# Block with differential attention, gated linear recurrence and squared-ReLU feed-forward layer

A Trainium2 kernel in Tile, and a series of changes to it. Each change is traced through the code, then its result is given.

The kernel keeps most activations transposed (features on partitions, 512 tokens on the free axis) and does each large product as three float32r matmuls over hi and lo parts made by `split` or, for streamed weights, by `cast`. Two `Weights` streams, `wa` and `wb`, fetch 512-row by 256-column weight pieces by DMA, cast them on ScalarE and VectorE, and count four cast slots in `slots`. `attention` runs a step table in which logits, softmax, transpose, value product and head norm of different heads overlap, while generators such as `ga` fill TensorE through `fill_in`. The recurrence, the attention and recurrence projections, the output projection and the feed-forward layer follow, with one PSUM pool up to the end of `attention`, a second up to `y_rnn` and a third after it. Data dependencies and tile slots are ordered from the traced accesses, and `InOrder` also fixes the issue order within VectorE, ScalarE and GpSimd.

## The kernel

This version passes the check below.

~~~python
import math
from contextlib import ExitStack
import numpy as np
import concourse.bass as bass
import concourse.tile as tile
from concourse import mybir
from concourse.masks import make_identity
from concourse._compat import with_exitstack
F32 = mybir.dt.float32
F32R = mybir.dt.float32r
I32 = mybir.dt.int32
AF = mybir.ActivationFunctionType
ALU = mybir.AluOpType
AX = mybir.AxisListType
ORDER = mybir.DependencyInfo(mybir.DependencyClass.NoSync, mybir.DependencyReason.DATA)
P = 128
S = 512
DM = 1024
NT = S // P
KT = DM // P
NH = 8
DFF = 4096
EPS = 1e-6
LAMBDA_INIT = 0.8 - 0.6 * math.exp(0.0)
NBUCKET = 32
TW = 640
MASKED = -1e30
C_CW, C_CB, C_BA, C_BX, C_LM, C_QG, C_KG, C_SG, C_G1, C_G2 = 0, 32, 40, 48, 56, 64, 65, 66, 67, 75
NSM = 83
@with_exitstack
def tile_block(ctx: ExitStack, tc: tile.TileContext, x, w_in, w_rga, w_rgx, w_pa, w_pr, w_o,
               w_up, w_dn, rel_bias, smalls, lamv, onehot, out):
    nc = tc.nc
    cp = ctx.enter_context(tc.tile_pool(name="cp", bufs=1))
    dp = ctx.enter_context(tc.tile_pool(name="dp", bufs=1, space=bass.MemoryType.DRAM))
    wp = ctx.enter_context(tc.tile_pool(name="wp", bufs=3))
    hp = ctx.enter_context(tc.tile_pool(name="hp", bufs=1))
    sm = ctx.enter_context(tc.tile_pool(name="sm", bufs=4))
    es_ps = ExitStack()
    def psum_pool(name):
        es_ps.close()
        return es_ps.enter_context(tc.tile_pool(name=name, bufs=1, space=bass.MemoryType.PSUM, reuse_waits="tile"))
    pp = psum_pool("ppa")
    nb = {"acc": 3, "at": 5}
    last = {}
    class InOrder:
        def __init__(self, engine):
            self.engine = engine
        def __getattr__(self, op):
            f = getattr(self.engine, op)
            def go(*a, **k):
                ins = f(*a, **k)
                i = ins.ins if hasattr(ins, "ins") else ins
                if self.engine in last:
                    tc.add_manual_dep(i, last[self.engine], ORDER, reason="order")
                last[self.engine] = i.name
                return ins
            return go
    V, A, G, T = InOrder(nc.vector), InOrder(nc.scalar), InOrder(nc.gpsimd), nc.tensor
    def psum(tag):
        return pp.tile([P, 512], F32, tag=tag, name=tag, bufs=nb[tag])
    slots = [4]
    class Weights:
        def __init__(self, ahead, raws):
            self.reqs, self.raw, self.units = [], [], []
            self.pos, self.done, self.ahead, self.raws = 0, 0, ahead, raws
        def cols(self, w, c0, k0=0, n=KT):
            for k0 in range(k0, k0 + n, 4):
                self.reqs.append((w[k0 * P:(k0 + 4) * P, c0:c0 + 256], 4))
            return self
        def fetch(self):
            while len(self.raw) < min(len(self.reqs), len(self.units) + self.raws):
                src, a = self.reqs[len(self.raw)]
                raw = wp.tile([P, a, 1024 // a], F32, tag="wraw", name="wraw", bufs=2)
                nc.sync.dma_start(raw, src.rearrange("(k p) c -> p k c", p=P))
                self.raw.append(raw)
        def cast(self, pool=None):
            assert pool or slots[0] > 0
            slots[0] -= 0 if pool else 1
            self.fetch()
            n = len(self.units)
            raw, a = self.raw[n], self.reqs[n][1]
            hi, lo = ((pool or wp).tile([P, a, 1024 // a], F32R, tag=t, name=t, bufs=2 if pool else 4) for t in ("whi", "wlo"))
            A.copy(hi, raw)
            V.tensor_tensor(out=lo, in0=raw, in1=hi.bitcast(F32), op=ALU.subtract)
            self.raw[n] = None
            self.units.append((hi, lo))
            self.fetch()
        def pump(self):
            if slots[0] > 0 and len(self.units) < min(len(self.reqs), self.pos + self.ahead):
                self.cast()
        def get(self):
            if len(self.units) == self.pos:
                self.cast()
            self.pos += 1
            return self.units[self.pos - 1]
        def free(self):
            slots[0] += 1
    def mm3(o, l, r, first, last):
        T.matmul(o, l[0], r[0], start=first, stop=False)
        T.matmul(o, l[0], r[1], start=False, stop=False)
        T.matmul(o, l[1], r[0], start=False, stop=last)
    def split(hi, lo, src, scale=None):
        if scale is None:
            A.copy(hi, src)
            V.tensor_tensor(out=lo, in0=src, in1=hi.bitcast(F32), op=ALU.subtract)
        else:
            A.activation(hi, src, AF.Copy, scale=scale)
            V.scalar_tensor_tensor(out=lo, in0=src, scalar=scale, in1=hi.bitcast(F32), op0=ALU.mult, op1=ALU.subtract)
    def cols_proj(ws, acts, done, by_col=False, nu=2):
        kn = 4 * nu
        going.append(1)
        if by_col:
            us, ps = [ws.get() for _ in range(nu)], []
            for c in range(2):
                cs = slice(c * P, (c + 1) * P)
                ps.append(psum("acc"))
                for k in range(kn):
                    hi, lo = us[k // 4]
                    mm3(ps[c], (hi[:, k % 4, cs], lo[:, k % 4, cs]), acts(k), k == 0, k == kn - 1)
                    if k % 4 == 3:
                        if c == 1:
                            ws.free()
                        else:
                            ws.pump()
                        if c + k == kn:
                            done(ps)
                            going.pop()
                        yield 2.6
            return
        ps = [psum("acc"), psum("acc")]
        for u in range(nu):
            hi, lo = ws.get()
            for k in range(4):
                kk = 4 * u + k
                r = acts(kk)
                for c in range(2):
                    cs = slice(c * P, (c + 1) * P)
                    mm3(ps[c], (hi[:, k, cs], lo[:, k, cs]), r, kk == 0, kk == kn - 1)
                if k == 3:
                    ws.free()
                if kk == kn - 1:
                    done(ps)
                    going.pop()
                ws.pump()
                yield 1.3
    def run(g):
        for _ in g:
            pass
    owed, going = [0.0], []
    def fill_in(filler, amount):
        owed[0] += amount
        while owed[0] > 0:
            got = next(filler, None)
            if got is None:
                owed[0] = 0.0
                break
            owed[0] -= got
    def chain(*gs):
        for g in gs:
            yield from g
    ident = cp.tile([P, P], F32, name="ident")
    make_identity(nc, ident)
    ones = cp.tile([P, 1], F32, name="ones")
    G.memset(ones, 1.0)
    warm = cp.tile([P, 1], F32, name="warm")
    A.activation(warm, ones, AF.Tanh)
    mhalf = cp.tile([P, 16], F32, name="mhalf")
    G.memset(mhalf, -0.5)
    def rstd_of(dst, ss, n, width):
        t = sm.tile([P, width], F32, tag="ms", name="ms")
        V.tensor_scalar(out=t, in0=ss, scalar1=1.0 / n, scalar2=EPS, op0=ALU.mult, op1=ALU.add)
        G.tensor_tensor(out=dst, in0=t, in1=mhalf[:, :width], op=ALU.pow)
    hT = [hp.tile([P, KT, S], F32R, tag=f"hT{j}", name=f"hT{j}") for j in range(2)]
    smt = cp.tile([P, NSM], F32, name="smt")
    def h_act(k):
        return hT[0][:, k, :], hT[1][:, k, :]
    def h_tok(k, t):
        ts = slice(t * P, (t + 1) * P)
        return hT[0][:, k, ts], hT[1][:, k, ts]
    def tok_proj(bank, ws, t):
        b = bank[:, 256 * (t % 2):256 * (t % 2) + 256]
        for k in range(KT):
            w = ws[k // 4]
            mm3(b, h_tok(k, t), (w[0][:, k % 4, :], w[1][:, k % 4, :]), k == 0, k == KT - 1)
            if t == NT - 1 and k % 4 == 3:
                wa.free()
        wa.pump()
    OQ, OK_, OV, OX, OG, OGA, OGR = (j * DM for j in range(7))
    wa = Weights(2, 2)
    wa.cols(w_in, OGA + 512)
    for j in range(4):
        for o in (OQ, OK_, OV):
            wa.cols(w_in, o + 256 * j)
    wa.cols(w_in, OGA + 768)
    for j in range(4):
        wa.cols(w_in, OGR + 256 * j)
    for j in range(4):
        wa.cols(w_pa, 256 * j)
    wb = Weights(1, 1)
    for j in range(4):
        wb.cols(w_in, OX + 256 * j).cols(w_in, OG + 256 * j)
    for j in range(4):
        wb.cols(w_pr, 256 * j)
    for j in range(4):
        wb.cols(w_o, 256 * j)
    for ch in range(2):
        for j in range(8):
            wb.cols(w_up, 2048 * ch + 256 * j)
        for j in range(4):
            wb.cols(w_dn, 256 * j, 16 * ch, 16)
    R, aT, mT = [None] * KT, [None] * NH, [None] * KT
    tgr, tga = [None] * KT, [None] * KT
    es_act = ExitStack()
    actp = es_act.enter_context(tc.tile_pool(name="actp", bufs=16, side="right", reuse_waits="tile"))
    def unit(name, dt=F32R):
        return actp.tile([P, 2, S], dt, tag="unit", name=name)
    def gate_out(dst, j, ps, rb=None):
        u = unit("gate", F32)
        for c in range(2):
            src = ps[c]
            if rb is not None:
                src = u[:, c, :]
                V.tensor_tensor(out=src, in0=ps[c], in1=rb, op=ALU.mult)
            A.activation(u[:, c, :], src, AF.Tanh, scale=0.5)
            dst[2 * j + c] = u[:, c, :]
    with tc.tile_pool(name="p1", bufs=1) as p1:
        on = p1.tile([P, P], F32, name="on")
        G.memset(on, 1.0)
        zero = p1.tile([P, 256], F32R, name="zero")
        V.memset(zero.bitcast(F32), 0.0)
        pw = psum("acc")
        for n in range(16):
            T.matmul(pw[:, :256], zero[:, :P], zero, start=True, stop=True)
        ssq = p1.tile([P, S], F32, name="ssq")
        xT = p1.tile([P, KT, S], F32, name="xT")
        hu = [p1.tile([P, KT, S], F32R, name=f"hu{z}", tag=f"hu{z}") for z in range(2)]
        raws = [[(wp if u else p1).tile([P, 4, 256], F32, name="wraw", tag="wraw", bufs=2) for u in range(2)] for z in range(2)]
        pieces = ((0, 1), (1, 2), (2, 4), (4, 6), (6, 8))
        for k0, k1 in pieces:
            nc.sync.dma_start(xT[:, k0:k1, :], x[k0 * P:k1 * P, :].rearrange("(k p) s -> p k s", p=P))
            if k0 == 0:
                nc.sync.dma_start(smt, smalls)
            for z in range(2):
                nc.sync.dma_start(raws[z][k0 // 4][:, k0 % 4:(k1 - 1) % 4 + 1, :],
                                  w_in[k0 * P:k1 * P, OGA + 256 * z:OGA + 256 * z + 256].rearrange("(k p) c -> p k c", p=P))
        wa.fetch()
        ws = [[[wp.tile([P, 4, 256], F32R, tag=t, name=t, bufs=4) for t in ("whi", "wlo")] for u in range(2)] for z in range(2)]
        ps = [[psum("at"), psum("at")] for z in range(2)]
        for k0, k1 in pieces:
            u, kk = k0 // 4, slice(k0 % 4, (k1 - 1) % 4 + 1)
            for k in range(k0, k1):
                split(hu[0][:, k, :], hu[1][:, k, :], xT[:, k, :], smt[:, C_G1 + k:C_G1 + k + 1])
                if k == k0:
                    for z in range(2):
                        split(ws[z][u][0][:, kk, :], ws[z][u][1][:, kk, :], raws[z][u][:, kk, :])
            for k in range(k0, k1):
                sq = ssq if k == 0 else p1.tile([P, S], F32, tag="sq", name="sq", bufs=2)
                A.activation(sq, xT[:, k, :], AF.Square)
                if k:
                    G.tensor_tensor(out=ssq, in0=ssq, in1=sq, op=ALU.add)
        def two(k):
            for z in range(2):
                for c in range(2):
                    w = ws[z][k // 4]
                    cs = slice(c * P, (c + 1) * P)
                    mm3(ps[z][c], (w[0][:, k % 4, cs], w[1][:, k % 4, cs]), (hu[0][:, k, :], hu[1][:, k, :]), k == 0, k == KT - 1)
        for k in range(5):
            two(k)
        slots[0] = 2
        wa.cast()
        pr = psum("at")
        for t in range(NT):
            T.matmul(pr[:, t:t + 1], ssq[:, t * P:(t + 1) * P], ones, start=True, stop=True)
        rs = sm.tile([P, NT], F32, tag="rs4", name="rs4")
        rstd_of(rs, pr[:, :NT], DM, NT)
        dg = p1.tile([P, S], F32, name="dg", tag="sq", bufs=2)
        for t in range(NT):
            A.activation(dg[:, t * P:(t + 1) * P], ident, AF.Copy, scale=rs[:, t:t + 1])
        two(5)
        wa.cast()
        rb = p1.tile([P, S], F32, name="rb")
        gu = cols_proj(wa, lambda k: (hu[0][:, k, :], hu[1][:, k, :]), lambda ps: gate_out(tga, 2, ps, rb))
        pb = psum("acc")
        T.matmul(pb, on, dg, start=True, stop=True)
        V.tensor_copy(rb, pb)
        two(6)
        two(7)
        slots[0] += 2
        for k in range(KT + 1):
            if k < KT:
                (G if k % 3 == 1 else V).tensor_tensor(out=xT[:, k, :], in0=xT[:, k, :], in1=rb, op=ALU.mult)
            if k > 0:
                split(hT[0][:, k - 1, :], hT[1][:, k - 1, :], xT[:, k - 1, :], smt[:, C_G1 + k - 1:C_G1 + k])
                next(gu)
        wa.pump()
        for z in range(2):
            gate_out(tga, z, ps[z], rb)
    qg = cp.tile([P, 1], F32, name="qg")
    V.tensor_scalar(out=qg, in0=smt[:, C_QG:C_QG + 1], scalar1=0.125, scalar2=None, op0=ALU.mult)
    kg = smt[:, C_KG:C_KG + 1]
    sg = cp.tile([P, 1], F32, name="sg")
    V.tensor_scalar(out=sg, in0=smt[:, C_SG:C_SG + 1], scalar1=1.0 - LAMBDA_INIT, scalar2=None, op0=ALU.mult)
    hb = cp.tile([P, 16], F32, name="hb")
    V.tensor_scalar(out=hb, in0=smt[:, C_BA:C_BA + 16], scalar1=0.5, scalar2=None, op0=ALU.mult)
    lneg = cp.tile([P, 1], F32, name="lneg")
    sp = cp.tile([P, 2, KT], F32, name="sp")
    tdram = dp.tile([NH, TW], F32, name="tdram")
    trep = [dp.tile([1, P * TW], F32, name=f"trep{h}", tag=f"trep{h}") for h in range(NH)]
    rdram = dp.tile([NH, S], F32, name="rdram")
    es_at = ExitStack()
    wk = es_at.enter_context(tc.tile_pool(name="wk", bufs=1, reuse_waits="tile"))
    toep = [wk.tile([P, S], F32, tag=f"toep{h}", name=f"toep{h}") for h in range(NH)]
    PT = []
    for half in range(2):
        PT.append([wk.tile([P, 2 + 2 * half, 256], F32R, name=f"pt{half}{z}", tag=f"pt{half}{z}") for z in range(2)])
        for z in range(2):
            G.memset(PT[half][z][:, 1 + 2 * half, 0:P].bitcast(F32), 0.0)
    def work(name):
        return wk.tile([P, S], F32, tag="pe", name=name, bufs=5)
    def bias_table():
        parts = ((0, 512), (512, 128))
        ohs = []
        for c0, n in parts:
            o = work("oh")
            nc.sync.dma_start(o[:64, :n], onehot[:, c0:c0 + n])
            ohs.append(o)
        rb = sm.tile([64, 32], F32, name="rbt", tag="rbt", bufs=1)
        G.memset(rb, 0.0)
        G.memset(rb[32:33, :], MASKED)
        nc.sync.dma_start(rb[0:NBUCKET, 0:NH], rel_bias)
        yield
        for (c0, n), o in zip(parts, ohs):
            ps = psum("at")
            T.matmul(ps[:32, :n], rb, o[:64, :n], start=True, stop=True)
            tb = work("tb")
            V.tensor_copy(tb[:32, :n], ps[:32, :n])
            nc.sync.dma_start(tdram[:, c0:c0 + n], tb[:NH, :n])
        yield
        for h in range(NH):
            nc.sync.dma_start(trep[h].rearrange("o (r y) -> o r y", r=P),
                              tdram[h:h + 1, :].rearrange("h (o y) -> h o y", o=1).broadcast_to([1, P, TW]))
            yield
            t0 = trep[h][0:1, :]
            nc.sync.dma_start(toep[h], bass.AP(tensor=t0.tensor, offset=t0.offset + 127, ap=[[TW - 1, P], [1, S]]))
    def lam_diff(lt):
        lv = lt[:, :256].rearrange("p (a b c) -> p a b c", a=2, b=2)
        pv = lt[:, 256:384].rearrange("p (a c) -> p a c", a=2)
        V.tensor_tensor(out=pv, in0=lv[:, :, 0, :], in1=lv[:, :, 1, :], op=ALU.mult)
        t2 = lambda n: sm.tile([P, 2], F32, name=n, tag=n, bufs=1)
        ls, le = t2("ls"), t2("le")
        V.tensor_reduce(out=ls, in_=pv, axis=AX.X, op=ALU.add)
        A.activation(le, ls, AF.Exp)
        V.scalar_tensor_tensor(out=lneg, in0=le[:, 1:2], scalar=-LAMBDA_INIT, in1=le[:, 0:1], op0=ALU.add, op1=ALU.subtract)
    def softplus():
        lam = smt[:, C_LM:C_LM + KT]
        t8 = lambda n: sm.tile([P, KT], F32, name=n, tag=n, bufs=1)
        ab, e, den, s, s2, po, tmp, mx = (t8(n) for n in ("ab", "e", "den", "s", "s2", "po", "tmp", "mxl"))
        V.tensor_scalar(out=mx, in0=lam, scalar1=-1.0, scalar2=0.0, op0=ALU.mult, op1=ALU.max)
        V.memset(po, 1.0 / 17.0)
        A.activation(ab, lam, AF.Abs)
        A.activation(e, ab, AF.Exp, scale=-1.0)
        yield
        V.tensor_scalar(out=den, in0=e, scalar1=2.0, scalar2=None, op0=ALU.add)
        yield
        V.reciprocal(tmp, den)
        yield
        V.tensor_tensor(out=s, in0=e, in1=tmp, op=ALU.mult)
        yield
        V.tensor_tensor(out=s2, in0=s, in1=s, op=ALU.mult)
        yield
        for j in range(7, -1, -1):
            V.tensor_tensor(out=tmp, in0=po, in1=s2, op=ALU.mult)
            yield
            V.tensor_scalar(out=po, in0=tmp, scalar1=1.0 / (2 * j + 1), scalar2=None, op0=ALU.add)
            yield
        V.tensor_tensor(out=tmp, in0=po, in1=s, op=ALU.mult)
        yield
        V.scalar_tensor_tensor(out=den, in0=tmp, scalar=2.0, in1=mx, op0=ALU.mult, op1=ALU.add)
        yield
        V.tensor_scalar(out=sp[:, 0, :], in0=den, scalar1=-4.0, scalar2=None, op0=ALU.mult)
        V.tensor_scalar(out=sp[:, 1, :], in0=den, scalar1=2.0, scalar2=None, op0=ALU.mult)
        yield
    def qkv_pair(j, qk, v):
        def proj(o, bank):
            ws = [wa.get(), wa.get()]
            for t in range(NT):
                if t % 2 == 0:
                    bank.append(psum("acc"))
                tok_proj(bank[t // 2], ws, t)
                yield 2.6
        def normed_a(b, qn):
            n = wk.tile([P, S], F32, tag="qn", name="qn", bufs=4)
            A.activation(n, b, AF.Square)
            ss = sm.tile([P, 8], F32, tag="ss8", name="ss8")
            V.tensor_reduce(out=ss, in_=n.rearrange("p (g d) -> p g d", g=8), axis=AX.X, op=ALU.add)
            rs = sm.tile([P, 8], F32, tag="rs8", name="rs8")
            rstd_of(rs, ss, 64, 8)
            qn.append(n)
            return b, n, rs
        def normed_b(b, n, rs):
            V.tensor_tensor(out=n.rearrange("p (g d) -> p g d", g=8), in0=b.rearrange("p (g d) -> p g d", g=8),
                            in1=rs.rearrange("p (g o) -> p g o", o=1).broadcast_to([P, 8, 64]), op=ALU.mult)
        def turn(qi, qn, gsc, hh):
            ps = psum("at")
            for t in range(NT):
                c0 = 256 * (t % 2) + P * hh
                T.transpose(out=ps[:, t * P:(t + 1) * P], in_=qn[t // 2][:, c0:c0 + P], identity=ident)
            d = unit("qkT")
            split(d[:, 0, :], d[:, 1, :], ps, gsc)
            qk[hh, qi] = d
        banks = {o: [] for o in (OQ, OK_, OV)}
        qn = {o: [] for o in (OQ, OK_)}
        pend, half = [], []
        for o, qi, gsc in ((OQ, 0, qg), (OK_, 1, kg), (OV, None, None)):
            for t, cost in enumerate(proj(o, banks[o])):
                half.append(None)
                ready = half.pop(0) if len(half) > 2 else None
                if ready:
                    normed_b(*ready)
                if t % 2 == 1:
                    b = banks[o][t // 2]
                    if o != OV:
                        half[-1] = normed_a(b, qn[o])
                    else:
                        vt = wk.tile([P, 2, 2, 256], F32R, tag="v", name="v", bufs=4)
                        split(vt[:, 0], vt[:, 1], b.rearrange("p (t c) -> p t c", t=2))
                        v.append(vt)
                if pend and t >= 2:
                    turn(*pend.pop(0))
                    cost += 0.45
                yield cost
                if j == 0 and o == OV and t == 0:
                    lam_diff(lt)
                if j == 0 and o != OQ:
                    next(bt)
            if o != OV:
                pend = [(qi, qn[o], gsc, 0), (qi, qn[o], gsc, 1)]
    def attention(fills, qks, vs, pads):
        st = {}
        def place(s):
            return s // NT, s % NT
        def logits(s):
            h, i = place(s)
            qk = qks[h // 2]
            qT, kT = qk[h % 2, 0], qk[h % 2, 1]
            N = max(256, P * (i + 1))
            lg = [psum("at"), psum("at")]
            for a, (x0, y0) in enumerate(((0, 0), (0, 1), (1, 0))):
                for c in range(2):
                    r = slice(64 * c, 64 * c + 64)
                    T.matmul(lg[c][:, :N], qT[r, x0, i * P:(i + 1) * P], kT[r, y0, :N], start=a == 0, stop=a == 2)
            st[s] = lg
        def soft_a(s):
            h, i = place(s)
            n = P * (i + 1)
            lg = st[s]
            mx = sm.tile([P, 2], F32, tag="mx", name="mx")
            pe = [work("pe") for _ in range(2)]
            for c in range(2):
                V.tensor_tensor_reduce(out=pe[c][:, :n], in0=lg[c][:, :n], in1=toep[h][:, 384 - P * i:512], scale=1.0,
                                       scalar=-3e38, op0=ALU.add, op1=ALU.max, accum_out=mx[:, c:c + 1])
            nm = sm.tile([P, 2], F32, tag="nm", name="nm")
            V.tensor_scalar(out=nm, in0=mx, scalar1=-1.0, scalar2=None, op0=ALU.mult)
            sums = sm.tile([P, 2], F32, tag="sums", name="sums")
            for c in range(2):
                A.activation(pe[c][:, :n], pe[c][:, :n], AF.Exp, bias=nm[:, c:c + 1], accum_out=sums[:, c:c + 1])
            st[s] = pe, sums
        def soft_b(s):
            n = P * (s % NT + 1)
            pe, sums = st[s]
            rc = sm.tile([P, 2], F32, tag="rc", name="rc")
            V.reciprocal(rc, sums)
            r2 = sm.tile([P, 1], F32, tag="r2", name="r2")
            V.tensor_scalar(out=r2, in0=rc[:, 1:2], scalar1=lneg, scalar2=None, op0=ALU.mult)
            V.tensor_scalar(out=pe[0][:, :n], in0=pe[0][:, :n], scalar1=rc[:, 0:1], scalar2=None, op0=ALU.mult)
            V.scalar_tensor_tensor(out=pe[0][:, :n], in0=pe[1][:, :n], scalar=r2, in1=pe[0][:, :n], op0=ALU.mult, op1=ALU.add)
            st[s] = pe[0]
        def turn(s):
            i = s % NT
            tp = psum("at")
            for b in range(i + 1):
                T.transpose(out=tp[:, b * P:(b + 1) * P], in_=st[s][:, b * P:(b + 1) * P], identity=ident)
            tv = tp[:, :P * (i + 1)].rearrange("p (b q) -> p b q", b=i + 1)
            half, qs = i // 2, slice((i % 2) * P, (i % 2) * P + P)
            pt = PT[half]
            split(pt[0][:, :i + 1, qs], pt[1][:, :i + 1, qs], tv)
        def av(s):
            h, i = place(s)
            half = i // 2
            pt = PT[half]
            if half == 0:
                st["av", h] = psum("at")
            o = st["av", h]
            for k in range(i + 1):
                vt = vs[h // 2][k // 2]
                hh = h % 2
                mm3(o[:, 256 * half:256 * half + 256], (vt[:, 0, k % 2, P * hh:P * hh + P], vt[:, 1, k % 2, P * hh:P * hh + P]),
                    (pt[0][:, k, :], pt[1][:, k, :]), k == 0, k == i)
        def post_a(h):
            o = st["av", h]
            of = wk.tile([P, S], F32, tag="of", name="of", bufs=2)
            sq = wk.tile([P, S], F32, tag="osq", name="osq")
            A.copy(of, o)
            A.activation(sq, o, AF.Square)
            st["of", h] = of, sq
        def post_b(h):
            of, sq = st["of", h]
            ps = psum("at")
            for t in range(NT):
                T.matmul(ps[:, t:t + 1], sq[:, t * P:(t + 1) * P], ones, start=True, stop=True)
            rs = sm.tile([P, NT], F32, tag="rs4", name="rs4")
            rstd_of(rs, ps[:, :NT], P, NT)
            G.dma_start(rdram[h, :].rearrange("(t p) -> p t", p=P), rs)
        def post_c(h):
            rb_ = wk.tile([P, S], F32, tag="osq", name="rb")
            G.dma_start(rb_, rdram[h:h + 1, :].broadcast_to([P, S]))
            st["rb", h] = rb_
        def post_d(h):
            of = st["of", h][0]
            V.tensor_tensor(out=of, in0=of, in1=st["rb", h], op=ALU.mult)
            aT[h] = unit("aT")
            split(aT[h][:, 0, :], aT[h][:, 1, :], of, sg)
        acts = {}
        def at(step, f, *a):
            acts.setdefault(step, []).append((f, a))
        for s in range(NH * NT):
            h, i = place(s)
            at(s, logits, s)
            at(s, soft_a, s)
            at(s + 1, soft_b, s)
            at(s + 2, turn, s)
            if i % 2 == 1:
                at(s + 3, av, s)
            if i == 3:
                at(s + 3, post_a, h)
                at(s + 4, post_b, h)
                at(s + 5, post_c, h)
                at(s + 7, post_d, h)
        order = [post_d, post_c, post_b, av, post_a, turn, logits, soft_a, soft_b]
        for step in sorted(acts):
            j = step // (2 * NT)
            if step >= 37:
                wb.pump()
            if step == 30:
                wa.ahead = wa.raws = 1
            if step == 36:
                wb.fetch()
            if step % (2 * NT) == 0 and j < NH // 2:
                run(fills[j])
                owed[0] = 0.0
            for f, a in sorted(acts[step], key=lambda z: order.index(z[0])):
                f(*a)
            next(bt, None)
            next(spg, None)
            fill_in(fills[min(j + 1, NH // 2)], pads[min(j, NH // 2)])
    def rnn_chunk(j, rp):
        def w2(name, dt=F32, bufs=2):
            return rp.tile([P, S], dt, tag=name, name=name, bufs=bufs)
        graw = rp.tile([P, 2, 2, P], F32, tag="graw", name="graw")
        for z, wsrc in enumerate((w_rga, w_rgx)):
            nc.sync.dma_start(graw[:, z], wsrc[2 * j:2 * j + 2].rearrange("n e f -> e n f"))
        gw = [rp.tile([P, 2, 2, P], F32R, tag=f"gw{z}", name=f"gw{z}") for z in range(2)]
        c1 = math.sqrt(2.0 / math.pi)
        d = [dict() for _ in range(2)]
        both = range(2)
        cw = lambda tap, c: smt[:, C_CW + 8 * tap + 2 * j + c:C_CW + 8 * tap + 2 * j + c + 1]
        def conv(px):
            def head():
                split(gw[0], gw[1], graw)
                for c in both:
                    t = 2 * j + c
                    d[c]["xc"] = w2("xc")
                    A.activation(d[c]["xc"], px[c], AF.Identity, scale=cw(3, c), bias=smt[:, C_CB + t:C_CB + t + 1])
            def tap(n):
                sh = 3 - n
                for c in both:
                    xc = d[c]["xc"]
                    V.scalar_tensor_tensor(out=xc[:, sh:], in0=px[c][:, :S - sh], scalar=cw(n, c), in1=xc[:, sh:], op0=ALU.mult, op1=ALU.add)
            def tail():
                for c in both:
                    d[c]["x2"] = w2("xh", F32R), w2("xl", F32R)
                    split(*d[c]["x2"], d[c]["xc"])
            return [head] + [lambda n=n: tap(n) for n in range(3)] + [tail]
        def gelu(pg):
            def a():
                for c in both:
                    d[c]["q"] = w2("q")
                    A.activation(d[c]["q"], pg[c], AF.Square)
                for c in both:
                    V.tensor_scalar(out=d[c]["q"], in0=d[c]["q"], scalar1=0.044715 * c1, scalar2=c1, op0=ALU.mult, op1=ALU.add)
            def b():
                for c in both:
                    V.tensor_tensor(out=d[c]["q"], in0=pg[c], in1=d[c]["q"], op=ALU.mult)
                for c in both:
                    A.activation(d[c]["q"], d[c]["q"], AF.Tanh)
            def e():
                for c in both:
                    V.scalar_tensor_tensor(out=d[c]["q"], in0=d[c]["q"], scalar=1.0, in1=pg[c], op0=ALU.add, op1=ALU.mult)
            return [a, b, e]
        def gates():
            for c in both:
                t = 2 * j + c
                th = []
                for z in range(2):
                    ps = psum("at")
                    mm3(ps, (gw[0][:, z, c, :], gw[1][:, z, c, :]), d[c]["x2"], True, True)
                    tt = w2(f"tt{z}")
                    A.activation(tt, ps, AF.Tanh, scale=0.5, bias=hb[:, 8 * z + t:8 * z + t + 1])
                    th.append(tt)
                d[c]["th"] = th
                ae = d[c]["ae"] = w2("ae")
                A.activation(ae, th[0], AF.Exp, scale=sp[:, 0, t:t + 1], bias=sp[:, 0, t:t + 1])
                A.activation(th[0], th[0], AF.Tanh, scale=sp[:, 1, t:t + 1], bias=sp[:, 1, t:t + 1])
        def lru():
            def a():
                for c in both:
                    w, ae = d[c]["th"][0], d[c]["ae"]
                    V.scalar_tensor_tensor(out=w, in0=ae, scalar=1.0, in1=w, op0=ALU.add, op1=ALU.mult)
            def b():
                for c in both:
                    w, ae = d[c]["th"][0], d[c]["ae"]
                    V.scalar_tensor_tensor(out=ae, in0=w, scalar=2.0, in1=w, op0=ALU.subtract, op1=ALU.mult)
                for c in both:
                    A.activation(d[c]["ae"], d[c]["ae"], AF.Sqrt, scale=-0.25)
            def e():
                for c in both:
                    V.scalar_tensor_tensor(out=d[c]["th"][1], in0=d[c]["th"][1], scalar=1.0, in1=d[c]["xc"], op0=ALU.add, op1=ALU.mult)
            def f():
                for c in both:
                    w = d[c]["th"][0]
                    A.activation(w, w, AF.Identity, scale=-1.0, bias=ones)
            def g():
                for c in both:
                    V.tensor_tensor(out=d[c]["th"][1], in0=d[c]["th"][1], in1=d[c]["ae"], op=ALU.mult)
            def h():
                for c in both:
                    V.tensor_tensor_scan(out=d[c]["ae"], data0=d[c]["th"][0], data1=d[c]["th"][1], initial=0.0, op0=ALU.mult, op1=ALU.add)
            def i():
                for c in both:
                    V.scalar_tensor_tensor(out=d[c]["q"], in0=d[c]["q"], scalar=0.5, in1=d[c]["ae"], op0=ALU.mult, op1=ALU.mult)
            def k():
                for c in both:
                    t = 2 * j + c
                    R[t] = rp.tile([P, 2, S], F32R, tag="R", name="R", bufs=8)
                    split(R[t][:, 0, :], R[t][:, 1, :], d[c]["q"])
            return [e, a, b, f, g, h, i, k]
        return conv, gelu, gates, lru
    def gate(dst, js):
        for j in js:
            yield from cols_proj(wa, h_act, lambda ps: gate_out(dst, j, ps), nb["at"] == 5)
    def y_attn():
        for j in range(4):
            def done(ps, j=j):
                for c in range(2):
                    d = tga[2 * j + c]
                    V.scalar_tensor_tensor(out=d, in0=d, scalar=1.0, in1=ps[c], op0=ALU.add, op1=ALU.mult)
            yield from cols_proj(wa, lambda k: (aT[k][:, 0, :], aT[k][:, 1, :]), done)
    def y_rnn(mh):
        for j in range(4):
            def done(ps, j=j):
                for c in range(2):
                    t = 2 * j + c
                    m = tgr[t]
                    V.scalar_tensor_tensor(out=m, in0=m, scalar=1.0, in1=ps[c], op0=ALU.add, op1=ALU.mult)
                    V.tensor_tensor(out=m, in0=m, in1=tga[t], op=ALU.add)
                    mT[t] = mh[0][:, t, :], mh[1][:, t, :]
                    split(mT[t][0], mT[t][1], m, 0.5)
            yield from cols_proj(wb, lambda k: (R[k][:, 0, :], R[k][:, 1, :]), done)
    ga = chain(gate(tga, [3]), gate(tgr, range(4)))
    bt = bias_table()
    next(bt)
    lt = work("lt")
    nc.sync.dma_start(lt[:, :256].rearrange("p (a b c) -> p a b c", a=2, b=2),
                      lamv.rearrange("(o a b c) -> o a b c", o=1, a=2, b=2).broadcast_to([P, 2, 2, 64]))
    spg = softplus()
    qks, vs = [{} for _ in range(4)], [[] for _ in range(4)]
    attention([qkv_pair(j, qks[j], vs[j]) for j in range(4)] + [ga], qks, vs, [3.6] * 4 + [2.8])
    while going:
        next(ga)
    wb.pump()
    es_at.close()
    pp = psum_pool("ppb")
    nb = {"acc": 6, "at": 2}
    with tc.tile_pool(name="rp", bufs=1, reuse_waits="tile") as rp:
        fill = chain(ga, y_attn())
        side = []
        spare = [0]
        def tick(cost):
            fill_in(fill, cost * 0.35)
            spare[0] += 1
            while side and spare[0] > 0:
                spare[0] -= 1
                side.pop(0)()
            spare[0] = min(spare[0], 1)
        keep = []
        pend = None
        for j in range(4):
            conv, gelu, gates, lru = rnn_chunk(j, rp)
            for n, cost in enumerate(cols_proj(wb, h_act, keep.append)):
                if pend and n == 2:
                    pend[0]()
                    side.extend(pend[1]())
                    pend = None
                tick(cost)
            side[:0] = conv(keep.pop())
            for cost in cols_proj(wb, h_act, keep.append):
                tick(cost)
            side.extend(gelu(keep.pop()))
            pend = gates, lru
        tick(2.6)
        pend[0]()
        side.extend(pend[1]())
        wa.ahead = 2
        while side:
            tick(4.0)
        run(fill)
        wb.ahead, wb.raws = 3, 2
        mh = [hp.tile([P, KT, S], F32R, tag=f"hT{j}", name=f"mT{j}") for j in range(2)]
        run(y_rnn(mh))
    es_act.close()
    pp = psum_pool("ppc")
    nb = {"acc": 8}
    fin = ctx.enter_context(tc.tile_pool(name="fin", bufs=1, reuse_waits="tile"))
    h2T = [fin.tile([P, KT, S], F32R, tag=f"h2T{j}", name=f"h2T{j}") for j in range(2)]
    x2 = fin.tile([P, KT, S], F32, name="x2")
    for k in range(0, KT, 2):
        nc.sync.dma_start(x2[:, k:k + 2, :], x[k * P:(k + 2) * P, :].rearrange("(k p) s -> p k s", p=P))
    ssq = fin.tile([P, S], F32, name="ssq")
    onesr = fin.tile([P, P], F32R, name="onesr")
    on = fin.tile([P, P], F32, name="on")
    G.memset(on, 1.0)
    V.tensor_copy(onesr, on)
    def merged(j):
        def done(ps):
            for c in range(2):
                t = 2 * j + c
                V.tensor_tensor(out=x2[:, t, :], in0=ps[c], in1=x2[:, t, :], op=ALU.add)
                split(h2T[0][:, t, :], h2T[1][:, t, :], x2[:, t, :], smt[:, C_G2 + t:C_G2 + t + 1])
            for c in range(2):
                t = 2 * j + c
                sq = ssq if t == 0 else fin.tile([P, S], F32, tag="relu", name="sq2", bufs=2)
                A.activation(sq, x2[:, t, :], AF.Square)
                if t:
                    G.tensor_tensor(out=ssq, in0=ssq, in1=sq, op=ALU.add)
        return cols_proj(wb, lambda k: mT[k], done)
    r2 = fin.tile([P, S], F32, name="r2")
    def norm2_a():
        s2 = [fin.tile([P, S], F32R, tag="rsq", name="s2", bufs=2) for _ in range(2)]
        split(s2[0], s2[1], ssq)
        return s2
    def norm2_b(s2):
        ps = psum("acc")
        T.matmul(ps, onesr, s2[0], start=True, stop=False)
        T.matmul(ps, onesr, s2[1], start=False, stop=True)
        V.tensor_scalar(out=r2, in0=ps, scalar1=1.0 / DM, scalar2=EPS, op0=ALU.mult, op1=ALU.add)
        V.reciprocal(r2, r2)
    for j in range(4):
        run(merged(j))
    for ch in range(2):
        up, uh = [], []
        def relu2(ps, j):
            for c in range(2):
                r = fin.tile([P, S], F32, tag="relu", name="relu", bufs=2)
                A.activation(r, ps[c], AF.Relu)
                q = fin.tile([P, S], F32, tag="rsq", name="rsq", bufs=2)
                A.activation(q, r, AF.Square)
                f = 2 * j + c
                if f < 8:
                    u = fin.tile([P, 2, S], F32R, tag="up", name="up", bufs=11)
                    u = u[:, 0, :], u[:, 1, :]
                else:
                    if f == 8:
                        uh[:] = [hp.tile([P, KT, S], F32R, tag=f"hT{z}", name=f"upT{z}") for z in range(2)]
                    u = uh[0][:, f - 8, :], uh[1][:, f - 8, :]
                split(u[0], u[1], q)
                up.append(u)
        for j in range(8):
            run(cols_proj(wb, lambda k: (h2T[0][:, k, :], h2T[1][:, k, :]), lambda ps: relu2(ps, j)))
            if ch == 0 and j == 1:
                s2 = norm2_a()
            if ch == 0 and j == 2:
                norm2_b(s2)
        def down(ps, t, ts):
            y = fin.tile([P, S], F32, tag="relu", name="y", bufs=2)
            V.tensor_tensor(out=y[:, ts], in0=ps[:, ts], in1=r2[:, ts], op=ALU.mult)
            V.tensor_tensor(out=x2[:, t, ts], in0=y[:, ts], in1=x2[:, t, ts], op=ALU.add)
            if ch == 1:
                nc.sync.dma_start(out[t * P:(t + 1) * P, ts], x2[:, t, ts])
        for j in range(4):
            if ch == 0 or j < 3:
                run(cols_proj(wb, lambda k: up[k], lambda ps: [down(ps[c], 2 * j + c, slice(0, S)) for c in range(2)], nu=4))
                continue
            us = [wb.get() for _ in range(4)]
            ps = [psum("acc"), psum("acc")]
            ps.append(psum("acc"))
            for c, h0, h1 in ((0, 0, S), (1, 0, 256), (2, 256, S)):
                cs, ts = slice((c > 0) * P, (c > 0) * P + P), slice(h0, h1)
                for k in range(16):
                    hi, lo = us[k // 4]
                    mm3(ps[c][:, ts], (hi[:, k % 4, cs], lo[:, k % 4, cs]), (up[k][0][:, ts], up[k][1][:, ts]), k == 0, k == 15)
                down(ps[c], 2 * j + (c > 0), ts)
    es_ps.close()
def _onehot():
    d = 511 - np.arange(TW)
    n = np.maximum(d, 0)
    nf = np.maximum(n, 1).astype(np.float32)
    large = 16 + (np.log(nf / np.float32(16)) / np.float32(math.log(8.0)) * np.float32(16)).astype(np.int32)
    b = np.where(n < 16, n, np.minimum(large, NBUCKET - 1))
    oh = np.zeros((64, TW), np.float32)
    for y in range(TW):
        oh[b[y] if d[y] >= 0 else NBUCKET, y] = 1.0
    return oh
def kernel(**inputs):
    import concourse.bacc as _bacc
    from concourse.bass_utils import run_bass_kernel_spmd as _run
    g = {k: np.asarray(v) for k, v in inputs.items()}
    pt = lambda a: a.reshape(-1, KT, P).transpose(2, 0, 1).reshape(P, -1)
    smalls = np.concatenate([
        pt(g["conv_w"][0]), pt(g["conv_b"]), pt(g["b_rg_a"].reshape(1, DM)), pt(g["b_rg_x"].reshape(1, DM)), pt(g["lru_lambda"]),
        np.tile(g["q_norm_g"][0], 2).reshape(P, 1), np.tile(g["k_norm_g"][0], 2).reshape(P, 1), g["subln_g"][0].reshape(P, 1), pt(g["norm_mix_g"]), pt(g["norm_mlp_g"])], axis=1)
    lamv = np.concatenate([g["lambda_q1"][0], g["lambda_k1"][0], g["lambda_q2"][0], g["lambda_k2"][0]])
    ins = dict(x=g["x"][0].T, w_in=g["w_in"][0], w_rga=g["w_rg_a"][0], w_rgx=g["w_rg_x"][0], w_pa=g["w_proj_attn"][0],
               w_pr=g["w_proj_rnn"][0], w_o=g["w_out"][0], w_up=g["w_up"][0], w_dn=g["w_down"][0], rel_bias=g["rel_bias"],
               smalls=smalls, lamv=lamv, onehot=_onehot())
    nc = _bacc.Bacc("TRN2", target_bir_lowering=False, num_devices=1)
    arrays, args = {}, []
    for name, a in ins.items():
        a = np.ascontiguousarray(a)
        arrays[f"in_{name}_dram"] = a
        args.append(nc.dram_tensor(f"in_{name}_dram", a.shape, mybir.dt.from_np(a.dtype), kind="ExternalInput").ap())
    args.append(nc.dram_tensor("out_0_dram", (DM, S), F32, kind="ExternalOutput").ap())
    with tile.TileContext(nc) as tc:
        tile_block(tc, *args)
    r = _run(nc, [arrays], core_ids=[0])
    return r.results[0]["out_0_dram"].T.reshape(1, S, DM)
~~~

## The check

Each version is built for the chip and then run in the instruction-level simulator with its race detector on. The run must end, and the outputs must be finite and agree with the reference within bounds. A version can fail by a data race (a PSUM bank conflict among them), a semaphore race, a deadlock, NaN or inf, wrong values, a read of memory that it has not written, or a refusal by the build. The simulator fills memory that was never written with NaN and refuses most reads of bytes that still belong to an earlier tile. Tile gives a tile its slot at its first write; tiles of one tag take their slots in the order in which the code first writes them, while other ready work may be reordered; a deadlock over slots is found when the kernel is built.

## Change 1, to the kernel above

~~~diff
--- before.py
+++ after.py
@@ -66,13 +66,13 @@
             self.pos, self.done, self.ahead, self.raws = 0, 0, ahead, raws
         def cols(self, w, c0, k0=0, n=KT):
             for k0 in range(k0, k0 + n, 4):
-                self.reqs.append((w[k0 * P:(k0 + 4) * P, c0:c0 + 256], 4))
+                self.reqs.append((w[k0 // 4, c0 // 256], 4))
             return self
         def fetch(self):
             while len(self.raw) < min(len(self.reqs), len(self.units) + self.raws):
                 src, a = self.reqs[len(self.raw)]
                 raw = wp.tile([P, a, 1024 // a], F32, tag="wraw", name="wraw", bufs=2)
-                nc.sync.dma_start(raw, src.rearrange("(k p) c -> p k c", p=P))
+                nc.sync.dma_start(raw, src.rearrange("p (k c) -> p k c", k=a))
                 self.raw.append(raw)
         def cast(self, pool=None):
             assert pool or slots[0] > 0
@@ -242,8 +242,9 @@
             if k0 == 0:
                 nc.sync.dma_start(smt, smalls)
             for z in range(2):
+                c0 = 256 * (k0 % 4)
                 nc.sync.dma_start(raws[z][k0 // 4][:, k0 % 4:(k1 - 1) % 4 + 1, :],
-                                  w_in[k0 * P:k1 * P, OGA + 256 * z:OGA + 256 * z + 256].rearrange("(k p) c -> p k c", p=P))
+                                  w_in[k0 // 4, OGA // 256 + z][:, c0:c0 + 256 * (k1 - k0)].rearrange("p (k c) -> p k c", c=256))
         wa.fetch()
         ws = [[[wp.tile([P, 4, 256], F32R, tag=t, name=t, bufs=4) for t in ("whi", "wlo")] for u in range(2)] for z in range(2)]
         ps = [[psum("at"), psum("at")] for z in range(2)]
@@ -258,7 +259,7 @@
                 sq = ssq if k == 0 else p1.tile([P, S], F32, tag="sq", name="sq", bufs=2)
                 A.activation(sq, xT[:, k, :], AF.Square)
                 if k:
-                    G.tensor_tensor(out=ssq, in0=ssq, in1=sq, op=ALU.add)
+                    V.tensor_tensor(out=ssq, in0=ssq, in1=sq, op=ALU.add)
         def two(k):
             for z in range(2):
                 for c in range(2):
@@ -277,19 +278,18 @@
         dg = p1.tile([P, S], F32, name="dg", tag="sq", bufs=2)
         for t in range(NT):
             A.activation(dg[:, t * P:(t + 1) * P], ident, AF.Copy, scale=rs[:, t:t + 1])
-        two(5)
+        two(6)
         wa.cast()
         rb = p1.tile([P, S], F32, name="rb")
         gu = cols_proj(wa, lambda k: (hu[0][:, k, :], hu[1][:, k, :]), lambda ps: gate_out(tga, 2, ps, rb))
         pb = psum("acc")
         T.matmul(pb, on, dg, start=True, stop=True)
         V.tensor_copy(rb, pb)
-        two(6)
         two(7)
         slots[0] += 2
         for k in range(KT + 1):
             if k < KT:
-                (G if k % 3 == 1 else V).tensor_tensor(out=xT[:, k, :], in0=xT[:, k, :], in1=rb, op=ALU.mult)
+                V.tensor_tensor(out=xT[:, k, :], in0=xT[:, k, :], in1=rb, op=ALU.mult)
             if k > 0:
                 split(hT[0][:, k - 1, :], hT[1][:, k - 1, :], xT[:, k - 1, :], smt[:, C_G1 + k - 1:C_G1 + k])
                 next(gu)
@@ -511,14 +511,15 @@
                 T.matmul(ps[:, t:t + 1], sq[:, t * P:(t + 1) * P], ones, start=True, stop=True)
             rs = sm.tile([P, NT], F32, tag="rs4", name="rs4")
             rstd_of(rs, ps[:, :NT], P, NT)
-            G.dma_start(rdram[h, :].rearrange("(t p) -> p t", p=P), rs)
+            G.dma_start(rdram[h, :].rearrange("(p t) -> p t", p=P), rs)
         def post_c(h):
             rb_ = wk.tile([P, S], F32, tag="osq", name="rb")
             G.dma_start(rb_, rdram[h:h + 1, :].broadcast_to([P, S]))
             st["rb", h] = rb_
         def post_d(h):
             of = st["of", h][0]
-            V.tensor_tensor(out=of, in0=of, in1=st["rb", h], op=ALU.mult)
+            ov = of.rearrange("e (t p) -> e p t", t=NT)
+            V.tensor_tensor(out=ov, in0=ov, in1=st["rb", h].rearrange("e (p t) -> e p t", t=NT), op=ALU.mult)
             aT[h] = unit("aT")
             split(aT[h][:, 0, :], aT[h][:, 1, :], of, sg)
         acts = {}
@@ -549,6 +550,8 @@
             if step % (2 * NT) == 0 and j < NH // 2:
                 run(fills[j])
                 owed[0] = 0.0
+            while step == NT * NH + 6 and going:
+                next(ga)
             for f, a in sorted(acts[step], key=lambda z: order.index(z[0])):
                 f(*a)
             next(bt, None)
@@ -820,8 +823,9 @@
         pt(g["conv_w"][0]), pt(g["conv_b"]), pt(g["b_rg_a"].reshape(1, DM)), pt(g["b_rg_x"].reshape(1, DM)), pt(g["lru_lambda"]),
         np.tile(g["q_norm_g"][0], 2).reshape(P, 1), np.tile(g["k_norm_g"][0], 2).reshape(P, 1), g["subln_g"][0].reshape(P, 1), pt(g["norm_mix_g"]), pt(g["norm_mlp_g"])], axis=1)
     lamv = np.concatenate([g["lambda_q1"][0], g["lambda_k1"][0], g["lambda_q2"][0], g["lambda_k2"][0]])
-    ins = dict(x=g["x"][0].T, w_in=g["w_in"][0], w_rga=g["w_rg_a"][0], w_rgx=g["w_rg_x"][0], w_pa=g["w_proj_attn"][0],
-               w_pr=g["w_proj_rnn"][0], w_o=g["w_out"][0], w_up=g["w_up"][0], w_dn=g["w_down"][0], rel_bias=g["rel_bias"],
+    tiled = lambda a: a.reshape(-1, 4, P, a.shape[1] // 256, 256).transpose(0, 3, 2, 1, 4).reshape(-1, a.shape[1] // 256, P, 1024)
+    ins = dict(x=g["x"][0].T, w_in=tiled(g["w_in"][0]), w_rga=g["w_rg_a"][0], w_rgx=g["w_rg_x"][0], w_pa=tiled(g["w_proj_attn"][0]),
+               w_pr=tiled(g["w_proj_rnn"][0]), w_o=tiled(g["w_out"][0]), w_up=tiled(g["w_up"][0]), w_dn=tiled(g["w_down"][0]), rel_bias=g["rel_bias"],
                smalls=smalls, lamv=lamv, onehot=_onehot())
     nc = _bacc.Bacc("TRN2", target_bir_lowering=False, num_devices=1)
     arrays, args = {}, []
~~~

Weights are pre-tiled on the host for contiguous loads, some GpSimd elementwise work moves to VectorE, the `two` calls are rearranged, `rdram` rows are stored p-major, and `ga` is drained late in `attention`. Two things are to be checked: whether `post_d` pairs each column of `of` with its own token's factor, and whether `ps[z][c]` accumulates every k from 0 to 7 exactly once.

`post_b` stores `rs[p, t]` at element 4p + t of the row, so column 4p + t of the broadcast tile holds the factor of token 128t + p. In `post_d`, `ov[e, p, t]` is column 128t + p of `of`, and the "e (p t) -> e p t" view of the row is its column 4p + t. Both views are [128, 128, 4] and name the same token at every index, so this place holds.

The banks `ps[z][c]` are accumulated only through `two`, which starts a group at `k == 0` and stops it at `k == KT - 1`. The loop `for k in range(5):` issues k = 0 to 4. The call after the `dg` scaling is now `two(6)`, the later `two(6)` is gone, and `two(7)` remains. The calls are 0, 1, 2, 3, 4, 6, 7, which is seven of eight.

Input rows 640 to 767 thus never enter the four banks. No instruction waits for ever or reads unwritten bytes, but `gate_out(tga, z, ps[z], rb)` builds `tga[0]` to `tga[3]` from incomplete sums, and those gates multiply the attention projection.

Verdict: it gives wrong values.

Result: the version gave wrong values.

~~~text
output 0 (1, 512, 1024): relative error 4.131e-02 (under 2e-2 is asked for); farthest at (0, 509, 1013): 2.6009392738342285 for 2.2433130741119385
~~~

## Change 2, to the kernel above

~~~diff
--- before.py
+++ after.py
@@ -511,7 +511,7 @@
                 T.matmul(ps[:, t:t + 1], sq[:, t * P:(t + 1) * P], ones, start=True, stop=True)
             rs = sm.tile([P, NT], F32, tag="rs4", name="rs4")
             rstd_of(rs, ps[:, :NT], P, NT)
-            G.dma_start(rdram[h, :].rearrange("(t p) -> p t", p=P), rs)
+            G.dma_start(rdram[h, :].rearrange("(p t) -> p t", p=P), rs)
         def post_c(h):
             rb_ = wk.tile([P, S], F32, tag="osq", name="rb")
             G.dma_start(rb_, rdram[h:h + 1, :].broadcast_to([P, S]))
~~~

The store in `post_b` now writes `rs` to `rdram[h, :]` in "(p t)" order instead of "(t p)" order. Two things are to be checked: whether the element order of `rdram[h, :]` matches the column order of `of` that `post_d` multiplies by `rb_`, and whether the store covers the whole row before `post_c` broadcasts it.

`rstd_of(rs, ps[:, :NT], P, NT)` leaves in `rs[p, t]` the factor of token 128t + p, because column t of `ps` came from `sq[:, t * P:(t + 1) * P]`. With "(p t) -> p t" that value goes to element 4p + t of `rdram[h, :]`. `post_c` broadcasts the row unchanged, and `post_d` multiplies `of` by it column for column with `in1=st["rb", h]`. Column m of `of` is token m, but element m of the row is `rs[m // 4, m % 4]`, the factor of token 128(m % 4) + m // 4. Token 1 is scaled by token 128's factor, token 2 by token 256's, and only tokens 0 and 511 keep their own.

The store has 128 × 4 = 512 elements, each to a different index, and the row has `S` = 512, so every element is written. `rdram` is a pool tile, so the broadcast's read is traced after the store's write and waits for it. No stale or unwritten value is read.

The row is complete but permuted, so nearly every token's attention output is normalised by another token's statistic, in all eight heads.

Verdict: it gives wrong values.

Result: the version gave wrong values.

~~~text
output 0 (1, 512, 1024): relative error 2.356e-01 (under 2e-2 is asked for); farthest at (0, 1, 197): -4.302918910980225 for -0.48726606369018555
~~~

## Change 3, to the kernel above

This one passes the check and is taken as given; some later changes start from it.

~~~diff
--- before.py
+++ after.py
@@ -66,13 +66,13 @@
             self.pos, self.done, self.ahead, self.raws = 0, 0, ahead, raws
         def cols(self, w, c0, k0=0, n=KT):
             for k0 in range(k0, k0 + n, 4):
-                self.reqs.append((w[k0 * P:(k0 + 4) * P, c0:c0 + 256], 4))
+                self.reqs.append((w[k0 // 4, c0 // 256], 4))
             return self
         def fetch(self):
             while len(self.raw) < min(len(self.reqs), len(self.units) + self.raws):
                 src, a = self.reqs[len(self.raw)]
                 raw = wp.tile([P, a, 1024 // a], F32, tag="wraw", name="wraw", bufs=2)
-                nc.sync.dma_start(raw, src.rearrange("(k p) c -> p k c", p=P))
+                nc.sync.dma_start(raw, src.rearrange("p (k c) -> p k c", k=a))
                 self.raw.append(raw)
         def cast(self, pool=None):
             assert pool or slots[0] > 0
@@ -242,8 +242,9 @@
             if k0 == 0:
                 nc.sync.dma_start(smt, smalls)
             for z in range(2):
+                c0 = 256 * (k0 % 4)
                 nc.sync.dma_start(raws[z][k0 // 4][:, k0 % 4:(k1 - 1) % 4 + 1, :],
-                                  w_in[k0 * P:k1 * P, OGA + 256 * z:OGA + 256 * z + 256].rearrange("(k p) c -> p k c", p=P))
+                                  w_in[k0 // 4, OGA // 256 + z][:, c0:c0 + 256 * (k1 - k0)].rearrange("p (k c) -> p k c", c=256))
         wa.fetch()
         ws = [[[wp.tile([P, 4, 256], F32R, tag=t, name=t, bufs=4) for t in ("whi", "wlo")] for u in range(2)] for z in range(2)]
         ps = [[psum("at"), psum("at")] for z in range(2)]
@@ -258,14 +259,14 @@
                 sq = ssq if k == 0 else p1.tile([P, S], F32, tag="sq", name="sq", bufs=2)
                 A.activation(sq, xT[:, k, :], AF.Square)
                 if k:
-                    G.tensor_tensor(out=ssq, in0=ssq, in1=sq, op=ALU.add)
+                    V.tensor_tensor(out=ssq, in0=ssq, in1=sq, op=ALU.add)
         def two(k):
             for z in range(2):
                 for c in range(2):
                     w = ws[z][k // 4]
                     cs = slice(c * P, (c + 1) * P)
                     mm3(ps[z][c], (w[0][:, k % 4, cs], w[1][:, k % 4, cs]), (hu[0][:, k, :], hu[1][:, k, :]), k == 0, k == KT - 1)
-        for k in range(5):
+        for k in range(6):
             two(k)
         slots[0] = 2
         wa.cast()
@@ -277,19 +278,18 @@
         dg = p1.tile([P, S], F32, name="dg", tag="sq", bufs=2)
         for t in range(NT):
             A.activation(dg[:, t * P:(t + 1) * P], ident, AF.Copy, scale=rs[:, t:t + 1])
-        two(5)
+        two(6)
         wa.cast()
         rb = p1.tile([P, S], F32, name="rb")
         gu = cols_proj(wa, lambda k: (hu[0][:, k, :], hu[1][:, k, :]), lambda ps: gate_out(tga, 2, ps, rb))
         pb = psum("acc")
         T.matmul(pb, on, dg, start=True, stop=True)
         V.tensor_copy(rb, pb)
-        two(6)
         two(7)
         slots[0] += 2
         for k in range(KT + 1):
             if k < KT:
-                (G if k % 3 == 1 else V).tensor_tensor(out=xT[:, k, :], in0=xT[:, k, :], in1=rb, op=ALU.mult)
+                V.tensor_tensor(out=xT[:, k, :], in0=xT[:, k, :], in1=rb, op=ALU.mult)
             if k > 0:
                 split(hT[0][:, k - 1, :], hT[1][:, k - 1, :], xT[:, k - 1, :], smt[:, C_G1 + k - 1:C_G1 + k])
                 next(gu)
@@ -511,14 +511,15 @@
                 T.matmul(ps[:, t:t + 1], sq[:, t * P:(t + 1) * P], ones, start=True, stop=True)
             rs = sm.tile([P, NT], F32, tag="rs4", name="rs4")
             rstd_of(rs, ps[:, :NT], P, NT)
-            G.dma_start(rdram[h, :].rearrange("(t p) -> p t", p=P), rs)
+            G.dma_start(rdram[h, :].rearrange("(p t) -> p t", p=P), rs)
         def post_c(h):
             rb_ = wk.tile([P, S], F32, tag="osq", name="rb")
             G.dma_start(rb_, rdram[h:h + 1, :].broadcast_to([P, S]))
             st["rb", h] = rb_
         def post_d(h):
             of = st["of", h][0]
-            V.tensor_tensor(out=of, in0=of, in1=st["rb", h], op=ALU.mult)
+            ov = of.rearrange("e (t p) -> e p t", t=NT)
+            V.tensor_tensor(out=ov, in0=ov, in1=st["rb", h].rearrange("e (p t) -> e p t", t=NT), op=ALU.mult)
             aT[h] = unit("aT")
             split(aT[h][:, 0, :], aT[h][:, 1, :], of, sg)
         acts = {}
@@ -549,11 +550,14 @@
             if step % (2 * NT) == 0 and j < NH // 2:
                 run(fills[j])
                 owed[0] = 0.0
+            while step == NT * NH + 6 and going:
+                next(ga)
             for f, a in sorted(acts[step], key=lambda z: order.index(z[0])):
                 f(*a)
             next(bt, None)
             next(spg, None)
-            fill_in(fills[min(j + 1, NH // 2)], pads[min(j, NH // 2)])
+            if step < NT * NH + 6:
+                fill_in(fills[min(j + 1, NH // 2)], pads[min(j, NH // 2)])
     def rnn_chunk(j, rp):
         def w2(name, dt=F32, bufs=2):
             return rp.tile([P, S], dt, tag=name, name=name, bufs=bufs)
@@ -820,8 +824,9 @@
         pt(g["conv_w"][0]), pt(g["conv_b"]), pt(g["b_rg_a"].reshape(1, DM)), pt(g["b_rg_x"].reshape(1, DM)), pt(g["lru_lambda"]),
         np.tile(g["q_norm_g"][0], 2).reshape(P, 1), np.tile(g["k_norm_g"][0], 2).reshape(P, 1), g["subln_g"][0].reshape(P, 1), pt(g["norm_mix_g"]), pt(g["norm_mlp_g"])], axis=1)
     lamv = np.concatenate([g["lambda_q1"][0], g["lambda_k1"][0], g["lambda_q2"][0], g["lambda_k2"][0]])
-    ins = dict(x=g["x"][0].T, w_in=g["w_in"][0], w_rga=g["w_rg_a"][0], w_rgx=g["w_rg_x"][0], w_pa=g["w_proj_attn"][0],
-               w_pr=g["w_proj_rnn"][0], w_o=g["w_out"][0], w_up=g["w_up"][0], w_dn=g["w_down"][0], rel_bias=g["rel_bias"],
+    tiled = lambda a: a.reshape(-1, 4, P, a.shape[1] // 256, 256).transpose(0, 3, 2, 1, 4).reshape(-1, a.shape[1] // 256, P, 1024)
+    ins = dict(x=g["x"][0].T, w_in=tiled(g["w_in"][0]), w_rga=g["w_rg_a"][0], w_rgx=g["w_rg_x"][0], w_pa=tiled(g["w_proj_attn"][0]),
+               w_pr=tiled(g["w_proj_rnn"][0]), w_o=tiled(g["w_out"][0]), w_up=tiled(g["w_up"][0]), w_dn=tiled(g["w_down"][0]), rel_bias=g["rel_bias"],
                smalls=smalls, lamv=lamv, onehot=_onehot())
     nc = _bacc.Bacc("TRN2", target_bir_lowering=False, num_devices=1)
     arrays, args = {}, []
~~~

## Change 4, on top of change 3

~~~diff
--- before.py
+++ after.py
@@ -278,13 +278,14 @@
         dg = p1.tile([P, S], F32, name="dg", tag="sq", bufs=2)
         for t in range(NT):
             A.activation(dg[:, t * P:(t + 1) * P], ident, AF.Copy, scale=rs[:, t:t + 1])
-        two(6)
+        two(5)
         wa.cast()
         rb = p1.tile([P, S], F32, name="rb")
         gu = cols_proj(wa, lambda k: (hu[0][:, k, :], hu[1][:, k, :]), lambda ps: gate_out(tga, 2, ps, rb))
         pb = psum("acc")
         T.matmul(pb, on, dg, start=True, stop=True)
         V.tensor_copy(rb, pb)
+        two(6)
         two(7)
         slots[0] += 2
         for k in range(KT + 1):
~~~

The call between the `dg` scaling and the second `wa.cast()` becomes `two(5)`, and `two(6)` is issued after `rb` is copied. Two things are to be checked: whether `ws[z][1]` still holds its weights when the later `two` calls read it, and whether all the `two` calls together add each k from 0 to 7 exactly once into `ps[z][c]`.

`ws` holds four tiles per tag, `whi` and `wlo`, each with `bufs=4`. Their first writes come in piece order: `ws[0][0]` and `ws[1][0]` in the first piece, `ws[0][1]` and `ws[1][1]` at k0 = 4. `slots[0] = 2` admits two casts before `two(7)`, and these take the two oldest slots, those of u = 0, whose last readers are the `two(3)` matmuls. `ws[z][1]` is read by `two(4)` up to `two(7)`, so its slots are not given away before those reads. This place holds.

In the version it starts from, the loop is `for k in range(6):`, which already issues k = 0 to 5. The diff leaves that loop alone and adds `two(5)`, then `two(6)` and `two(7)`. The calls are 0, 1, 2, 3, 4, 5, 5, 6, 7: nine for eight chunks. Only k = 0 passes start; by the Trainium skill's PSUM page a matmul without the first flag adds where the bit is set.

Rows 640 to 767 are therefore counted twice in all four banks, and `tga[0]` to `tga[3]` are tanh values of wrong sums.

Verdict: it gives wrong values.

Result: the version gave wrong values.

~~~text
output 0 (1, 512, 1024): relative error 3.788e-02 (under 2e-2 is asked for); farthest at (0, 509, 1013): 1.9092490673065186 for 2.2433130741119385
~~~

## Change 5, on top of change 3

~~~diff
--- before.py
+++ after.py
@@ -518,8 +518,7 @@
             st["rb", h] = rb_
         def post_d(h):
             of = st["of", h][0]
-            ov = of.rearrange("e (t p) -> e p t", t=NT)
-            V.tensor_tensor(out=ov, in0=ov, in1=st["rb", h].rearrange("e (p t) -> e p t", t=NT), op=ALU.mult)
+            V.tensor_tensor(out=of, in0=of, in1=st["rb", h], op=ALU.mult)
             aT[h] = unit("aT")
             split(aT[h][:, 0, :], aT[h][:, 1, :], of, sg)
         acts = {}
@@ -537,7 +536,7 @@
                 at(s + 3, post_a, h)
                 at(s + 4, post_b, h)
                 at(s + 5, post_c, h)
-                at(s + 7, post_d, h)
+                at(s + 8, post_d, h)
         order = [post_d, post_c, post_b, av, post_a, turn, logits, soft_a, soft_b]
         for step in sorted(acts):
             j = step // (2 * NT)
@@ -550,14 +549,13 @@
             if step % (2 * NT) == 0 and j < NH // 2:
                 run(fills[j])
                 owed[0] = 0.0
-            while step == NT * NH + 6 and going:
+            while step == 4 * NH + NT + 3 and going:
                 next(ga)
             for f, a in sorted(acts[step], key=lambda z: order.index(z[0])):
                 f(*a)
             next(bt, None)
             next(spg, None)
-            if step < NT * NH + 6:
-                fill_in(fills[min(j + 1, NH // 2)], pads[min(j, NH // 2)])
+            fill_in(fills[min(j + 1, NH // 2)], pads[min(j, NH // 2)])
     def rnn_chunk(j, rp):
         def w2(name, dt=F32, bufs=2):
             return rp.tile([P, S], dt, tag=name, name=name, bufs=bufs)
~~~

`post_d` multiplies `of` by the broadcast row without rearranged views and runs one step later, the `ga` drain moves to step 39, and `fill_in` runs at every step. Two things are to be checked: whether the single "osq" slot holding `rb` can be released before the next head's `post_a` needs it, and whether the element order of `rdram[h, :]` matches the columns of `of`.

Tag "osq" has one slot, used in turn by `sq` of `post_a` and `rb` of `post_c`. For head h, `post_a` is at step 4h + 6, `post_c` at 4h + 8 and, with `at(s + 8, post_d, h)`, `post_d` at 4h + 11. `post_a` of head h + 1 is at 4h + 10, one step before the multiply that last reads `rb`.

Take h = 0. At step 10, ScalarE's Square into `sq` of head 1 waits for `rb` of head 0. Next in that step comes `turn` of s = 8: its `A.copy(hi, src)` stands behind the Square in `A`'s order, and its VectorE subtract reads that `hi`. The multiply of `post_d` for head 0 is traced at step 11, behind that subtract in `V`'s order. So Square waits for the multiply, the multiply for the subtract, the subtract for the copy, and the copy for Square. With both engines stopped, casts cannot release "wraw" and evacuations cannot release "acc".

The second place is also broken: the row is stored p-major, so column 1 of `of` would take token 128's factor. The build meets the slot circle before any value is computed.

Verdict: it deadlocks.

Result: the version deadlocked.

~~~text
DeadlockException: Deadlock detected!
Tile wraw_1868 (needed by I-1869, InstDMACopy from kernel.py::75) is waiting for a slot of tag 'wraw' (without tag= or offset=, a tile's tag is its name) of pool 'wp' (bufs=2); all of that tag's slots are held by wraw_1664, wraw_1694.
Tile osq_1774 (needed by I-1776, InstActivation from kernel.py::52) is waiting for a slot of tag 'osq' (without tag= or offset=, a tile's tag is its name) of pool 'wk' (bufs=1); all of that tag's slots are held by rb_1595.
Tile acc_1993 (needed by I-1994, InstMatmult from kernel.py::100) is waiting for a slot of tag 'acc' (without tag= or offset=, a tile's tag is its name) of pool 'ppa' (bufs=3); all of that tag's slots are held by acc_1635, acc_1736, acc_1839.
[cut]
~~~

## Change 6, on top of change 3

~~~diff
--- before.py
+++ after.py
@@ -556,8 +556,7 @@
                 f(*a)
             next(bt, None)
             next(spg, None)
-            if step < NT * NH + 6:
-                fill_in(fills[min(j + 1, NH // 2)], pads[min(j, NH // 2)])
+            fill_in(fills[min(j + 1, NH // 2)], pads[min(j, NH // 2)])
     def rnn_chunk(j, rp):
         def w2(name, dt=F32, bufs=2):
             return rp.tile([P, S], dt, tag=name, name=name, bufs=bufs)
~~~

The guard on `fill_in` is removed, so `fill_in` is also called on `ga` at the last step of `attention`, after `post_d`. Two things are to be checked: whether any `cols_proj` group left open there is completed before `es_at` and the PSUM pool close, and whether the "unit" and weight slots its tiles need can be released by work already issued.

`ga` is five by-column `cols_proj` groups of four yields each, 20 in all, at 2.6 apiece. `fill_in` draws on it from step 24: eight steps at 3.6 and steps 32 to 36 at 2.8 make 42.8, which takes 17 yields and leaves `owed[0]` at −1.4. Step 37 has no entry in `acts`. At step 38 the loop on `going` takes yields 18, 19 and 20, and the twentieth runs `done(ps)` and `going.pop()`. After `post_d` the unguarded `fill_in` raises `owed[0]` to 1.4, resumes past the last yield, gets `None` and sets `owed[0] = 0.0`. No group is open when `es_at` and the PSUM pool close.

That call asks for no tile. The live units are four for `tga`, four for `tgr` and eight for `aT`, exactly `bufs=16`; the last query and key units are read by `logits` no later than step 31. The final group's weight units were released by its two `ws.free()` calls.

What remains changed is `owed[0]`, so `y_attn` starts at the first `tick`. By then every `aT[h]` has been written, and it takes two of six "acc" banks.

Verdict: it passes the check.

Result: the version passed the check.

## Change 7, on top of change 6

~~~diff
--- before.py
+++ after.py
@@ -511,9 +511,9 @@
                 T.matmul(ps[:, t:t + 1], sq[:, t * P:(t + 1) * P], ones, start=True, stop=True)
             rs = sm.tile([P, NT], F32, tag="rs4", name="rs4")
             rstd_of(rs, ps[:, :NT], P, NT)
-            G.dma_start(rdram[h, :].rearrange("(p t) -> p t", p=P), rs)
+            G.dma_start(rdram[h, :].rearrange("(t p) -> p t", p=P), rs)
         def post_c(h):
-            rb_ = wk.tile([P, S], F32, tag="osq", name="rb")
+            rb_ = wk.tile([P, S], F32, tag="orb", name="rb")
             G.dma_start(rb_, rdram[h:h + 1, :].broadcast_to([P, S]))
             st["rb", h] = rb_
         def post_d(h):
~~~

`post_b` stores `rs` to `rdram[h, :]` in "(t p)" order, and the broadcast tile `rb_` gets its own tag "orb" instead of sharing "osq". Two things are to be checked: whether SBUF has room for "orb" and its one slot is released by each `post_d` before the next `post_c`, and whether `post_d`'s "(p t)" view of `rb_` matches the stored order.

Per partition, "wk" held `toep` 8 × 2 KiB, `PT` 4 + 8, "pe" 5 × 2, "qn" 4 × 2, "v" 4 × 4, "of" 2 × 2 and "osq" 2: 68 KiB. The new tag "orb" is another [128, 512] float32 tile, so the pool becomes 70 KiB. Open beside it are `wp` (8 + 16 + 16 = 40), `hp` (32) and `actp` (16 × 4 = 64), 136 KiB. With rows padded to 32 bytes, `cp` takes 1,216 bytes and `sm` 1,600, another 2.75 KiB. The Trainium skill's SBUF page leaves about 208 KiB usable, so about 208 − 138.75 = 69.25 KiB remain. The 68 KiB pool fits and the 70 KiB pool does not.

The slot itself would turn over: `post_d` of head h is at step 4h + 10, before the next `post_c` at 4h + 12.

The second place is broken as well. The row is now t-major, yet `post_d` reads it as "(p t)", so token 128 (p = 0, t = 1) would take column 1, token 1's factor. That fault needs a run; the pool is refused when the kernel is built.

Verdict: the build refuses it.

Result: the version was refused by the build.

~~~text
ValueError: Not enough space for pool "wk" with 70 kb per partition, max_allocated=0 in MemoryType.SB. There was 69.09375 kb per partition left
  Pool allocated at kernel.py:312
  line 838, in kernel: tile_block(tc, *args)
~~~

## Change 8, on top of change 6

~~~diff
--- before.py
+++ after.py
@@ -285,11 +285,12 @@
         pb = psum("acc")
         T.matmul(pb, on, dg, start=True, stop=True)
         V.tensor_copy(rb, pb)
+        two(6)
         two(7)
         slots[0] += 2
         for k in range(KT + 1):
             if k < KT:
-                V.tensor_tensor(out=xT[:, k, :], in0=xT[:, k, :], in1=rb, op=ALU.mult)
+                (G if k % 3 == 1 else V).tensor_tensor(out=xT[:, k, :], in0=xT[:, k, :], in1=rb, op=ALU.mult)
             if k > 0:
                 split(hT[0][:, k - 1, :], hT[1][:, k - 1, :], xT[:, k - 1, :], smt[:, C_G1 + k - 1:C_G1 + k])
                 next(gu)
~~~

A `two(6)` call is added before `two(7)`, and the `xT` by `rb` multiplies with k % 3 == 1 move from VectorE to GpSimd. Two things are to be checked: whether the full sequence of `two` calls adds each k exactly once into `ps[z][c]`, and whether each GpSimd product in `xT[:, k, :]` is complete before `split` reads it for `hT`.

In the version it starts from, `for k in range(6):` issues `two(0)` to `two(5)`, the call after the `dg` scaling is `two(6)`, and `two(7)` follows the copy into `rb`. The diff inserts another `two(6)` between that copy and `two(7)`. The calls become 0, 1, 2, 3, 4, 5, 6, 6, 7. `mm3` gets start only at `k == 0` and stop only at `k == KT - 1`, so both calls with k = 6 add their three products into the same open group.

All four banks `ps[z][c]` therefore hold the contribution of input rows 768 to 895 twice. `gate_out(tga, z, ps[z], rb)` multiplies them by `rb` and takes the tanh, so `tga[0]` to `tga[3]`, gate columns 0 to 511, are wrong and later scale the attention projection.

The second place holds. For k = 1, 4 and 7 GpSimd writes `xT[:, k, :]` from SBUF operands only, `rb` being the SBUF copy of `pb`. `split` for that k is traced one iteration later, and its ScalarE and VectorE reads of `xT[:, k, :]` are dependencies on that write. The gates alone spoil the output.

Verdict: it gives wrong values.

Result: the version gave wrong values.

~~~text
output 0 (1, 512, 1024): relative error 3.788e-02 (under 2e-2 is asked for); farthest at (0, 484, 28): -2.3142566680908203 for -2.648361921310425
~~~
